# A change to a kernel

A Trainium2 kernel in raw Bass. Each change is traced through the code before it is run; then its result is given, and at the end why.

## The inputs

From the reference program:

~~~python
D_MODEL = 1024
BATCH = 1
SEQ = 512
DEPTH = 2
ROPE_THETA = 10000.0
QBLOCK = 128
NORM_EPS = 1e-6
NEG_INF = -1e30
MLA_HEADS = 8
MLA_Q_LORA = 384
MLA_KV_LORA = 256
MLA_NOPE = 64
MLA_ROPE = 32
MLA_V = 64
SWA_HEADS = 8
SWA_KV_HEADS = 2
SWA_HD = 64
SWA_WINDOW = 128
DIFF_HEADS = 4
DIFF_HD = 64
FOX_HEADS = 8
FOX_HD = 64
FORGET_BIAS_MEAN = 3.0
EVEN_WIDTH = MLA_HEADS * MLA_V + SWA_HEADS * SWA_HD
ODD_WIDTH = DIFF_HEADS * 2 * DIFF_HD + FOX_HEADS * FOX_HD
EVEN_SPLITS = [MLA_Q_LORA, MLA_KV_LORA, MLA_ROPE, SWA_HEADS * SWA_HD,
               SWA_KV_HEADS * SWA_HD, SWA_KV_HEADS * SWA_HD, EVEN_WIDTH]
ODD_SPLITS = [DIFF_HEADS * 2 * DIFF_HD, DIFF_HEADS * 2 * DIFF_HD, DIFF_HEADS * 2 * DIFF_HD,
              FOX_HEADS * FOX_HD, FOX_HEADS * FOX_HD, FOX_HEADS * FOX_HD, FOX_HEADS, ODD_WIDTH]
EVEN_IN = sum(EVEN_SPLITS)
ODD_IN = sum(ODD_SPLITS)
DEPTH_2 = 1
HEAD_DIM = D_MODEL // 16
NSA_HEADS = 6
NSA_KV_GROUPS = 2
CMP_BLOCK = 32
CMP_STRIDE = 16
def setup_inputs(seed=0):
    out = dict(first_inputs(seed))
    for name, value in second_inputs(seed + 1).items():
        if name != "x":
            out[name + "_2"] = value
    return out
def setup_inputs(seed=0):
    import zlib
    import numpy as np
    out = dict(_drawn_inputs(seed))
    spreads = {}
    factors = {'b_ada': 2.783,
     'g_pre': 4.689,
     'g_post': 5.957,
     'ev_q_norm': 8.0,
     'ev_kv_norm': 8.0,
     'ev_sinks': 8.0,
     'od_subln': 8.0,
     'cmp_pos_2': 8.0,
     'w_ck1_2': 4.346,
     'w_ck2_2': 4.326,
     'hg_norm_w_2': 5.814,
     'rel_bias_2': 4.435}
    for name, (base, spread) in spreads.items():
        noise = np.random.default_rng([zlib.crc32(name.encode()), seed]).standard_normal(out[name].shape)
        drawn = base * np.exp(spread * noise) if base else spread * noise
        out[name] = jnp.asarray(drawn.astype(out[name].dtype))
    for name, factor in factors.items():
        out[name] = (out[name] * factor).astype(out[name].dtype)
    return out
~~~

## The kernel

This version passes the check below. Parts that the changes do not touch are left out, as marked.

~~~python
from contextlib import ExitStack
import math
import numpy as np
import concourse.bass as bass
from concourse import mybir
F32 = mybir.dt.float32
ALU = mybir.AluOpType
ACT = mybir.ActivationFunctionType
AX = mybir.AxisListType
P = 128
D = 1024
S = 512
T = S // P
KT = D // P
NEG = -1e30
QL, KVL, RD = 384, 256, 32
NH = 8
MN = 64
MQ = MN + RD
# ... lines 20 to 44 left out
def constants():
# ... lines 46 to 60 left out
    for l in range(NLEV - 1):
        h = 1 << l
        lev.append((s // (2 * h) == t // (2 * h)) & (s % (2 * h) < h) & (t % (2 * h) >= h))
    lev.append(s == t)
# ... lines 65 to 77 left out
GATES = [("gate0", 1, 0), ("gate0", 0, 1), ("gate0", 1, 1), ("gate0", 0, 2), ("gate0", 1, 2), ("gate0", 0, 3),
         ("gate0", 1, 3)]
FILLERS = [
    [(("w", "gate0", 0), []), (("w", "gate0", 1), [])]
# ... lines 82 to 109 left out
def filler_schedule(L):
    names = [t for _, tiles in FILLERS[L] for t in tiles]
    counts, done = [], []
    for n, steps in SPREAD[L]:
        mine, names = names[:n], names[n:]
        ends, total = [], 0
        for t in mine:
            total += UNITS.get(t[0], KT)
            ends.append((total, t))
        at = 0
        for k in range(1, steps + 1):
            upto = total * k // steps
            counts.append(upto - at)
            done.append([t for e, t in ends if at < e <= upto])
            at = upto
    assert not names
    return counts, done
def pr_plan():
    jobs, chunks = [], []
    def chunk(name, names):
        if name not in chunks:
            chunks.append(name)
# ... lines 132 to 139 stand in the diff
        for i in LEFT[L]:
            jobs.extend(next_input(L + 1, i))
    def fillers(L):
        for name, tiles in FILLERS[L]:
            chunk(name, tiles)
    jobs.append(("cols",))
    for c in range(4):
        if c == 3:
            jobs.extend(("hT", 0, k) for k in range(HT_FIRST))
        chunk(("ada", 0, c), [("adas", 0, c)])
        jobs.append(("adac", 0, c))
    jobs.extend(("hT", 0, k) for k in range(HT_FIRST, KT))
    chunk(("w", "cq"), [("cq", i) for i in range(T)])
# ... lines 153 to 165 stand in the diff
    def with_transposes(a, b, ahead=()):
        u = []
        for i in range(T):
            if i == T - 1:
                u.extend(ahead)
            u.append((a, i))
# ... lines 172 to 180 stand in the diff
    chunk(("w", "dk"), with_transposes("dk", "dkT"))
    chunk(("w", "dv"), [("dv", i) for i in range(T)])
    jobs.extend([("gate1", 0, 0), ("gate1", 0, 1)])
    fillers(1)
    last_tile(1)
    chunk(("w", "kvc"), [("vs", i) for i in range(T - 1)] + next_input(2, T - 1)
          + [("kc",), ("vc",), ("ks",), ("vs", T - 1)])
    chunk(("w", "kw"), [("kw",)] + [("vwg", i) for i in range(T)])
    chunk(("w", "nq"), [("nq", m) for m in range(3)])
    chunk(("w", "ck1"), [("ckh",)])
    chunk(("w", "cv1"), [("cvh",)])
    jobs.extend([("kcT",), ("vcT", 0), ("vcT", 1), ("nz", 0)])
    fillers(2)
    chunks.extend([("wo", 2, 0), ("wo", 2, 1)])
    for c in range(T + 1):
        if c < T - 1:
            jobs.append(("kbT", c))
        if c:
            jobs.extend([("mT", 2, c - 1, 0), ("mT", 2, c - 1, 1), ("y", 2, c - 1, 0), ("y", 2, c - 1, 1)])
        if c < T - 1:
            jobs.append(("st", c))
    chunk_end[("wo", 2, 0)] = chunk_end[("wo", 2, 1)] = len(jobs)
    return jobs, chunks, chunk_end
# ... lines 204 to 206 left out
def attention_plan(L):
    groups = []
    if L == 0:
        for i in range(T):
            groups.append(("mla", i, [[("mla", h, i)] for h in range(NH)]))
            groups.append(("swa", i, [[("swa", h, i)] for h in row_halves(NH)]))
    elif L == 1:
        groups += [("dif", i, [[("dif", 2 * h, i), ("dif", 2 * h + 1, i)] for h in range(DH)]) for i in range(T)]
        groups += [("fox", i, [[("fox", h, i)] for h in range(NH)]) for i in range(T)]
# ... lines 216 to 222 left out
def ring_slots(chunks):
    slots, turn, kept = {}, 0, {}
    for c in chunks:
# ... lines 226 to 233 left out
        if c[:2] == ("w", "gate0"):
# ... lines 235 to 241 left out
LOOK = 2
_CONSTS = ["cos_head", "sin_head", "cos_lat", "sin_lat", "causal", "strict", "window", "ident",
           "levels", "cmp_ok", "onehot_r"]
def two_block_kernel(nc, A, C, out):
    jobs, chunks, chunk_end = pr_plan()
    prn = {name: n for n, name in enumerate(jobs)}
    beside = {t for L in range(3) for _, tiles in FILLERS[L] for t in tiles}
    beside |= {("gate0", 0, 0), ("gate1", 0, 0), ("gate1", 0, 1), ("nz", 0)}
    bank_of, nth, per_bank, turn = [], [], [0] * 8, [0, 0]
    for name in jobs:
# ... lines 252 to 255 left out
        bank_of.append(b)
        nth.append(per_bank[b])
    with ExitStack() as ctx:
# ... lines 259 to 275 left out
        tok = sb("tok", [P, T, D])
# ... lines 277 to 284 left out
        cosh_ = trig[:, 0:256].rearrange("p (i d) -> p i d", i=T)
        sinh_ = trig[:, 256:512].rearrange("p (i d) -> p i d", i=T)
# ... lines 287 to 304 left out
        sink = sb("sink", [P, 2, NH])
# ... lines 306 to 312 left out
        rsum = sb("rsum", [P, 16, NH])
        nmax = sb("nmax", [P, 16, NH])
        esink = sb("esink", [P, 16, NH])
        fbias = sb("fbias", [NH, 1])
# ... lines 317 to 332 left out
        a0 = carve([("mqT", (NH, S), MQ), ("mkT", (NH, S), MQ), ("mV", (T, NH * MN), P),
                    ("sqT", (4, S), P), ("skT", (S,), P), ("sV", (T, P), P), ("krr", (T, RD), P),
                    ("cqT", (3, S), P), ("ckvT", (2, S), P)])
        a1 = carve([("dqT", (DH, S), P), ("dkT", (DH, S), P), ("dV", (T, 512), P),
                    ("fqT", (NH, S), MN + 2), ("fkT", (NH, S), MN + 2), ("fV", (T, 512), P)])
# ... lines 338 to 347 left out
        onehot_r = arena[0:33, 17024:17664]
        tbl = arena[0:33, 17664:17664 + NSH]
        blk = {"k": stage[:, 0:992].rearrange("p (c n) -> p c n", c=16),
               "v": stage[:, 1024:1024 + 992].rearrange("p (c n) -> p c n", c=16)}
        Y = [arena[:, o:o + NLEV * 384].rearrange("p (l m t) -> p l m t", l=NLEV, m=3)
             for o in (0, 2688)]
        slot = ring_slots(chunks)
        spare = ring[:, slot["w", "hi"], :]
        qb = [v.rearrange("p (m t) -> p m t", m=3) for v in (arena[:, 5376:5760], spare[:, 2048:2432])]
        kb = [v.rearrange("p (m t) -> p m t", m=3) for v in (arena[:, 5760:6144], spare[:, 2432:2816])]
        att_all = spare[:, 2816:3328]
        att = [att_all[:, 256 * n:256 * n + 256].rearrange("p (r t) -> p r t", r=2) for n in range(2)]
        ybuf2 = spare[:, 0:2048].rearrange("p (b n) -> p b n", b=2)
        kbT = arena[:, 6144:6528]
        dec = [arena[:, 6528 + 4 * r:6531 + 4 * r] for r in range(2)]
        state = arena[:, 6656:7040].rearrange("p (m e) -> p m e", m=3)
        hgnorm = arena[:, 17600:17984]
        gm = stage[:, 0:2 * GW].rearrange("p (r n) -> p r n", r=2)
        levels = grow[:, 0:GW]
        lng = arena[:, 7680:8704]
        lnb = arena[:, 8704:9728]
        cqn = stage[:, 0:1536].rearrange("p (i n) -> p i n", i=T)
# ... lines 370 to 375 stand in the diff
        gpost = arena[:, 14464:15488]
        strip_sums = [arena[:, 15488:16000], arena[:, 17408:17920]]
        grows = [arena[:, 16384:17408], grow]
        zm = stage[:, 0:1024].rearrange("p (b n) -> p b n", b=2)
        pb = stage[:, 1024:3072].rearrange("p (b n) -> p b n", b=NP)
        frow = arena[0:NH, 16384:16896]
        nfrow = arena[0:NH, 16896:17408]
        pr_done = sem("pr_done")
        pr_free = [sem(f"pr_free{i}") for i in range(8)]
        w_in = [sem(f"w_in{i}") for i in range(RING)]
        v_in = sem("v_in")
        x_in = sem("x_in")
        c_in = sem("c_in")
        oh_in = sem("oh_in")
        row_in = sem("row_in")
        l1_in = sem("l1_in")
        l2_in = sem("l2_in")
        hg_in = sem("hg_in")
        ln_in = sem("ln_in")
        frow_in = sem("frow_in")
        rel_out = sem("rel_out")
        rep_out = sem("rep_out")
# ... lines 398 to 447 left out
        po_v = sem("po_v")
        po_e = sem("po_e")
        plan = [attention_plan(L) for L in range(3)]
        s_no, v_no, g_no, last_v = {}, {}, {}, {}
        s_units, v_units = [], []
        for L in range(3):
            for g, (kind, i, vus) in enumerate(plan[L]):
                for j, sus in enumerate(vus):
                    v_no[L, g, j] = len(v_units)
                    for su in sus:
                        s_no[su] = len(s_units)
                        s_units.append((L, g, su, len(v_units)))
                    v_units.append((L, g, j, sus))
                g_no[L, g] = len(g_no)
                last_v[L, g] = len(v_units) - 1
        post_no = {}
        for v, e in enumerate(v_units):
            if e[3][0][0] in ("dif", "cmp"):
                post_no[v] = len(post_no)
        def steps(L):
            mine = [v for v, e in enumerate(v_units) if e[0] == L]
            s_all = [s for s, e in enumerate(s_units) if e[0] == L]
# ... lines 470 to 476 stand in the diff
                nxt = max(nxt, upto + 1)
                yield v, v_units[v], new
        def score_operands(su):
            kind, h, i = su
            q = slice(i * P, i * P + P)
            nk = (i + 1) * P
            tail = slice(S - nk, S)
            if kind == "mla":
                return a0["mqT"][:, h, q], a0["mkT"][:, h, 0:nk], causal[:, tail], MQ ** -0.5, nk
            if kind == "swa":
                r, j = 64 * (h // 4), h % 4
                k0 = max(i - 1, 0) * P
                return (a0["sqT"][r:r + 64, j, q], a0["skT"][r:r + 64, k0:nk],
                        window[:, 256 - (nk - k0):256], MN ** -0.5, nk - k0)
            if kind == "dif":
                r = 64 * (h % 2)
                return (a1["dqT"][r:r + 64, h // 2, q], a1["dkT"][r:r + 64, h // 2, 0:nk],
                        causal[:, tail], MN ** -0.5, nk)
            if kind == "fox":
                return a1["fqT"][:, h, q], a1["fkT"][:, h, 0:nk], causal[:, tail], 1.0, nk
            r, m = 64 * (h // HPG), h % HPG
            if kind == "cmp":
# ... lines 499 to 504 left out
        def value_blocks(su):
            kind, h, i = su
            if kind == "mla":
                return [a0["mV"][:, k, h * 64:h * 64 + 64] for k in range(i + 1)]
            if kind == "swa":
                r = 64 * (h // 4)
                return [a0["sV"][:, k, r:r + 64] for k in range(max(i - 1, 0), i + 1)]
# ... lines 512 to 521 left out
        def take(eng, name):
            p = prn[name]
            eng.wait_ge(pr_done, p + 1)
            return JB[bank_of[p]]
        def drained(eng, name):
            p = prn[name]
            for b in range(8):
                got = [q for q in range(max(0, p - 15), p + 1) if bank_of[q] == b]
                if got:
                    eng.wait_ge(pr_free[b], nth[got[-1]])
        def banks_back(eng, name):
            for b in range(2, 8):
                last = [q for q in range(prn[name] + 1) if bank_of[q] == b][-1]
                eng.wait_ge(pr_free[b], nth[last])
# ... lines 536 to 538 left out
        def used(eng, name):
            eng.wait_ge(pr_done, prn[name] + 1)
# ... lines 541 to 544 left out
        def chunk_parts(name):
# ... lines 546 to 553 left out
            if n in ("uq", "ukv"):
                w = A["ev_w_uq"][0] if n == "uq" else A["ev_w_ukv"][0]
# ... lines 556 to 562 left out
            at = {"cq": (ev, 0, 384), "ckv": (ev, 384, 288), "sq": (ev, 672, 512), "skv": (ev, 1184, 256),
# ... lines 564 to 568 left out
            elif n == "gate0":
# ... lines 570 to 577 left out
        for name in (("gate0", 0, 0), ("gate1", 0, 0), ("gate1", 0, 1), ("nz", 0)):
# ... lines 579 to 592 left out
        def _(sp):
            for n, c in enumerate(chunks):
# ... lines 595 to 597 left out
                if c == ("w", "gate0", 0):
                    used(sp, ("ukv", T - 1, 1))
                    sp.dma_start(bgate, rows(A["b_ada"], D, 2 * D)).then_inc(row_in, 16)
                    sp.dma_start(gpost, rows(A["g_post"], D)).then_inc(row_in, 16)
                    drained(sp, ("relrow", 1))
                    sp.dma_start(one, relrow).then_inc(rel_out, 16)
                if c == ("ada", 1, 4):
                    drained(sp, ("adag", 0, 1))
# ... lines 606 to 626 left out
        def _(pe):
# ... lines 628 to 635 left out
            def weights(c):
                pe.wait_ge(w_in[slot[c]], w_val[c])
                return w_view[c]
# ... lines 639 to 642 left out
            def token_major(name, W, i, c0, n, src=hT, K=KT):
                b = begin(name)
                contract(b[:, 0:n], lambda k: src[:, k, i * P:i * P + P], lambda k: W[:, k, c0:c0 + n],
                         K).then_inc(pr_done, 1)
            def feature_major(name, W, c0, m=P):
                b = begin(name)
                contract(b[0:m, :], lambda k: W[:, k, c0:c0 + m], lambda k: hT[:, k, :], KT).then_inc(pr_done, 1)
            def transposes(name, srcs, m=P):
                b = begin(name)
                for j, s in enumerate(srcs):
                    tr = pe.transpose(b[0:m, j * P:j * P + P], s, ident[:, :])
                tr.then_inc(pr_done, 1)
            FEATURE = {"fq": P, "fk": P, "ff": NH, "sbq": P, "sbk": P, "hf": P, "hq": P}
# ... lines 656 to 667 left out
            def tile_matmuls(name):
                kind = name[0]
                if kind in ("mT", "hT"):
# ... lines 671 to 675 left out
                    rows_ = x if name[:2] == ("hT", 2) else tok
# ... lines 677 to 682 left out
                W = None if kind in ("adac", "adag") else weights(("wo", L, h) if kind == "y" else chunk_of[name])
# ... lines 684 to 699 left out
                if kind == "adas":
                    w = P // STRIPS
                    for k in range(KT):
                        j = k % STRIPS
                        mm = pe.matmul(b[w * j:w * j + w, :], cond[:, k:k + 1].to_broadcast([P, w]), W[:, k, :],
# ... lines 705 to 710 left out
                for k in range(KT):
                    w = W[:, k, :]
# ... lines 713 to 723 left out
            def whole_tile(name):
                for _ in tile_matmuls(name):
                    pass
            def make_hT(upto=KT, first=0):
                for k in range(first, upto):
                    if k == 0:
                        pe.wait_ge(xn_s, T)
                    transposes(("hT", 0, k), [tok[:, i, k * P:k * P + P] for i in range(T)])
                if upto == KT:
                    drained(pe, ("hT", 0, KT - 1))
            def attention(L):
# ... lines 735 to 755 left out
                for r, (v, (_, g, j, sus), new) in enumerate(steps(L)):
                    for s in new:
                        if s_units[s][2] == ("fox", 0, 0):
                            drained(pe, ("fv", T - 1))
                            pe.wait_ge(frow_in, 32 * NH)
                        if s_units[s][2] == ("sb", 0, 0):
                            drained(pe, ("sbvz", T - 1))
# ... lines 763 to 788 left out
            def output_tile(i):
                for g in range(2):
                    b = begin(("mT", 2, i, g))
                    for j in range(4):
                        if (g, j) == (0, 0):
                            pe.wait_ge(hof, i + 1)
                        tr = pe.transpose(b[:, j * P:j * P + P], tok[:, i, (4 * g + j) * P:(4 * g + j + 1) * P],
# ... lines 796 to 799 left out
                drained(pe, ("mT", 2, i, 1))
                for h in range(2):
                    W = weights(("wo", 2, h))
                    b = begin(("y", 2, i, h))
                    for k in range(KT):
                        mm = pe.matmul(b[:, :], hT[:, k, i * P:i * P + P], W[:, k, :], start=(k == 0), stop=(k == KT - 1))
# ... lines 806 to 808 left out
            def last_tile(L):
# ... lines 810 to 813 left out
                for name in finish_tile(L, T - 1):
                    whole_tile(name)
                for i in LEFT[L]:
                    for name in next_input(L + 1, i):
                        whole_tile(name)
# ... lines 819 to 823 left out
            for c in range(4):
                if c == 3:
                    make_hT(upto=HT_FIRST)
                W = weights(("ada", 0, c))
                b = begin(("adas", 0, c))
                w = P // STRIPS
                for k in range(KT):
                    j = k % STRIPS
                    mm = pe.matmul(b[w * j:w * j + w, :], cond[:, k:k + 1].to_broadcast([P, w]), W[:, k, :],
                                   start=(k < STRIPS), stop=(k >= KT - STRIPS))
                mm.then_inc(pr_done, 1)
                freed(pe, ("adas", 0, c))
                b = begin(("adac", 0, c))
                for m in range(4):
                    mm = pe.matmul(b[:, m:m + 1], (d1, d2)[c % 2][:, m * P:m * P + P], pick[:, :],
                                   start=True, stop=True)
                mm.then_inc(pr_done, 1)
            make_hT(first=HT_FIRST)
            W = weights(("w", "cq"))
            for i in range(T):
                token_major(("cq", i), W, i, 0, 384)
            W = weights(("w", "ckv"))
            for i in range(T):
                token_major(("ckv", i), W, i, 0, 288)
            pe.wait_ge(oh_in, 32)
            pe.wait_ge(pool_seq, 2)
            for r in range(2):
# ... lines 851 to 862 stand in the diff
                W = weights(("w", w))
                for i in range(T + 1):
# ... lines 865 to 870 stand in the diff
                            transposes((tr_name, i - 1, g),
                                       [tile[:, (i - 1) % 2, (4 * g + j) * MQ:(4 * g + j + 1) * MQ] for j in range(4)], MQ)
            def roped(name, n, nt, tile):
                W = weights(("w", name[0]))
                for i in range(T + 1):
                    if name[0] == "dq" and i < T:
                        if i == T - 1:
                            for job in next_input(1, i):
                                whole_tile(job)
# ... lines 880 to 892 stand in the diff
            roped(("dk", "dkT"), 512, 4, rtok)
            W = weights(("w", "dv"))
            for i in range(T):
                token_major(("dv", i), W, i, 0, 512)
            whole_tile(("gate1", 0, 0))
            whole_tile(("gate1", 0, 1))
            banks_back(pe, ("gate1", 0, 1))
            attention(1)
            last_tile(1)
            W = weights(("w", "kvc"))
            for i in range(T - 1):
                input_ready(2, i)
                token_major(("vs", i), W, i, 384, P)
            for job in next_input(2, T - 1):
                whole_tile(job)
            input_ready(2, T - 1)
            for n, name in enumerate((("kc",), ("vc",), ("ks",))):
                feature_major(name, W, n * P)
            token_major(("vs", T - 1), W, T - 1, 384, P)
            pe.wait_ge(l2_in, 16 * N_L2)
            W = weights(("w", "kw"))
            feature_major(("kw",), W, 0)
            for i in range(T):
                token_major(("vwg", i), W, i, P, 146)
            W = weights(("w", "nq"))
            for m in range(3):
                feature_major(("nq", m), W, m * P)
            for n, name in (("k", "ckh"), ("v", "cvh")):
                W = weights(("w", f"c{n}1"))
                pe.wait_ge(blk_s, 1 if n == "k" else 2)
                b = begin((name,))
                contract(b[:, 0:NG * NC], lambda k: W[:, k, :], lambda k: blk[n][:, k, :], 16).then_inc(pr_done, 1)
            drained(pe, ("cvh",))
# ... lines 926 to 931 left out
            whole_tile(("nz", 0))
            pe.wait_ge(rel_in, 16)
            banks_back(pe, ("nz", 0))
            attention(2)
            drained(pe, ("hi", T - 1))
# ... lines 937 to 940 left out
            for c in range(T):
# ... lines 942 to 965 left out
                def outputs(m):
                    n = c * HP + m
                    if m == 0:
                        if c >= 2:
                            pe.wait_ge(hof, c - 1)
                        if c > 0:
                            drained(pe, ("st", c - 1))
# ... lines 973 to 998 left out
                if c < T - 1:
                    drained(pe, ("kbT", c))
# ... lines 1001 to 1008 left out
        def _(act):
            seen = Ticks()
            def link(ins):
                n = seen.next("act_seq")
                ins.then_inc(act_seq, 1)
                act.wait_ge(act_seq, n)
# ... lines 1015 to 1017 left out
            def release(ins, name):
                p = prn[name]
                give(ins, pr_free[bank_of[p]], nth[p])
# ... lines 1021 to 1024 left out
            def copy(dst, src, scale=1.0):
                return act.activation(dst, src, ACT.Copy, scale=scale)
# ... lines 1027 to 1035 left out
            def exp_neg(name, n):
                t = (t1, t2)[len(gates_seen) % 2][:, 0:n]
                gates_seen.append(name)
# ... lines 1039 to 1042 left out
            def heads(v, j=4):
                return v.rearrange("p (j t) -> p j t", j=j)
# ... lines 1045 to 1050 left out
            def input_half(L, i):
# ... lines 1052 to 1055 left out
                if L == 2:
                    ins = copy(hT[:, 0:4, t], heads(b[:, :]))
# ... lines 1058 to 1064 left out
            def mixed_half(L, i):
                b = take(act, ("mT", L, i, 0))
                release(copy(hT[:, 0:4, i * P:i * P + P], heads(b[:, :])), ("mT", L, i, 0))
            def result_half(L, i):
                b = take(act, ("y", L, i, 0))
                release(copy(tok[:, i, 0:512], b[:, :]), ("y", L, i, 0))
# ... lines 1071 to 1079 left out
            def tile_done(name):
                kind = name[0]
                if kind in ("gate0", "gate1"):
# ... lines 1083 to 1087 left out
                elif kind == "ff":
                    act.wait_ge(ff_b, 1)
                    link(act.activation(d2[0:NH, :], d2[0:NH, :], ACT.Exp))
                    say(act.activation(d2[0:NH, :], d2[0:NH, :], ACT.Ln, bias=1.0), ff_a, "ff_a")
                    act.wait_ge(frow_s, 1)
                    act.wait_ge(pool_seq, 4)
                    for h in range(NH):
                        act.dma_start(a1["fqT"][MN + 1:MN + 2, h, :], frow[h:h + 1, :]).then_inc(frow_in, 16)
                        act.dma_start(a1["fkT"][MN:MN + 1, h, :], nfrow[h:h + 1, :]).then_inc(frow_in, 16)
                elif kind == "fq":
                    m = name[1]
                    b = take(act, name)
                    link(copy(a1["fqT"][0:MN, 2 * m, :], b[0:MN, :], MN ** -0.5))
                    release(copy(a1["fqT"][0:MN, 2 * m + 1, :], b[MN:P, :], MN ** -0.5), name)
                elif kind in ("sbq", "sbk"):
                    b = take(act, name)
                    release(copy(a2[kind][:, name[1], :], b[:, :], MN ** -0.5 if kind == "sbq" else 1.0), name)
                elif kind == "hq":
                    b = take(act, name)
                    release(copy(a2["hq"][:, name[1], :], b[:, :]), name)
                elif kind == "hf":
                    chains.append(forget_tile(name[1]))
# ... lines 1110 to 1115 left out
                elif kind == "y":
                    chains.append(residual_chain(*name[1:3]))
            chains = []
            def forget_tile(m):
                key, u = a2["key"][:, m, :], a2["b"][:, m, :]
                b = take(act, ("hf", m))
                release(copy(a2["hq"][:, m, :], b[:, :]), ("hf", m))
# ... lines 1123 to 1130 left out
            def attention(L):
# ... lines 1132 to 1144 left out
                for r_, (v, (_, g, j, sus), new) in enumerate(steps(L)):
                    for s in new:
# ... lines 1147 to 1155 left out
                        if su[0] == "sb":
# ... lines 1157 to 1161 left out
                            pending.append(s)
# ... lines 1163 to 1169 left out
                    if s_units[-1][0] == L and s_no[sus[-1]] + LOOK >= len(s_units) - 1:
# ... lines 1171 to 1177 left out
                    give(copy(pts[0:r, v % 2, 0:w], PT[v % 2][0:r, 0:w]), pt_ev[v % 2], v // 2 + 1)
# ... lines 1179 to 1195 left out
            def output_tile(i):
                drained(act, ("y", 2, i, 1))
                yb = ybuf2[:, i % 2, :]
                say(act.activation(tok[:, i, :], yb, ACT.Copy, accum_out=ss[:, 0:1]), sq_s, "sq_s")
                hear(mean_s, "mean_s")
                say(act.activation(tok[:, i, :], yb, ACT.Square, bias=lam[:, 7:8], accum_out=ss[:, 0:1]), sq_s, "sq_s")
                rsqrt()
            def last_tile(L):
# ... lines 1204 to 1212 left out
                say(act.activation(stage[:, 0:D], tok[:, i, :], ACT.Square, accum_out=ss[:, 0:1]), sq_s, "sq_s")
# ... lines 1214 to 1229 left out
            for dst, name in ((cosh_, "cos_head"), (sinh_, "sin_head"), (cosl, "cos_lat"), (sinl, "sin_lat")):
                act.dma_start(dst[:, :, :], C[name].rearrange("(i p) d -> p i d", p=P)).then_inc(c_in, 16)
            act.dma_start(causal[:, :], C["causal"]).then_inc(c_in, 16)
            act.dma_start(window[:, :], C["window"]).then_inc(c_in, 16)
            act.dma_start(sink[:, 0, :], rows(A["ev_sinks"], NH)).then_inc(c_in, 16)
            act.dma_start(lamr[:, :, :], bass.AP(A["od_lambda"].tensor, 0, [[0, P], [64, 4], [1, 64]])).then_inc(c_in, 16)
            act.dma_start(subln[:, :], rows(A["od_subln"], 2 * MN)).then_inc(c_in, 16)
            act.dma_start(fbias[:, :], A["od_forget_bias"].rearrange("o h -> h o"),
                          allow_slow_non_contiguous=True).then_inc(c_in, 16)
            rsqrt(T)
            hT_even()
            for i in range(T):
                token_square(("cq", i), QL)
            for i in range(T):
                token_square(("ckv", i), KVL)
            for name, nk, dst, g in (("cqT", 3, a0["cqT"], qn), ("ckvT", 2, a0["ckvT"], kvn)):
                for i in range(T):
                    b = take(act, (name, i))
                    for k in range(nk):
                        ins = act.activation(dst[:, k, i * P:i * P + P], b[:, k * P:k * P + P], ACT.Copy,
                                             scale=g[:, k:k + 1])
                        if k < nk - 1:
# ... lines 1252 to 1257 stand in the diff
            for i in range(T):
                if i >= 2:
                    used(act, ("mkT", i - 2, 1))
                for g in range(2):
                    b = take(act, ("ukv", i, g))[:, :].rearrange("p (h d) -> p h d", h=4)
                    kt = ktok[:, i % 2, 384 * g:384 * g + 384].rearrange("p (h d) -> p h d", h=4)
                    link(copy(kt[:, :, 0:MN], b[:, :, 0:MN]))
# ... lines 1265 to 1273 stand in the diff
            tile_done(("gate0", 0, 0))
            attention(0)
            last_tile(0)
            for n in ("dq", "dk"):
                for i in range(T):
                    if n == "dq" and i == 2:
                        input_half(1, T - 1)
                    b = take(act, (n + "T", i))
                    release(copy(a1[n + "T"][:, :, i * P:i * P + P], heads(b[:, :])), (n + "T", i))
            for i in range(T):
                b = take(act, ("dv", i))
                release(copy(a1["dV"][:, i, :], b[:, :]), ("dv", i))
            act.wait_ge(lam_a, 1)
            say(act.activation(lam[:, 2:4], lam[:, 0:2], ACT.Exp), lam_b, "lam_b")
            tile_done(("gate1", 0, 0))
            tile_done(("gate1", 0, 1))
            attention(1)
            act.wait_ge(ob_free, g_no[1, len(plan[1]) - 1] + 1)
            act.dma_start(a2["ck2"], A["w_ck2_2"][0]).then_inc(l2_in, 16)
            act.dma_start(a2["cv2"], A["w_cv2_2"][0]).then_inc(l2_in, 16)
            act.dma_start(a2["cmpok"], C["cmp_ok"].rearrange("(i p) n -> p i n", p=P)).then_inc(l2_in, 16)
            act.dma_start(causal[:, :], C["strict"]).then_inc(l2_in, 16)
            last_tile(1)
            for i in range(T - 1):
                b = take(act, ("vs", i))
                release(copy(a2["vs"][:, i, :], b[:, 0:P]), ("vs", i))
# ... lines 1300 to 1303 left out
            for n, dst in (("k", kvC["k"]), ("v", kvC["v"])):
                b = take(act, (n + "c",))
                for g in range(NG):
                    link(copy(dst[0:MN, g, :], b[MN * g:MN * g + MN, :]))
                    ins = copy(dst[MN:P, g, 0:S - 1], b[MN * g:MN * g + MN, 1:S])
# ... lines 1309 to 1312 left out
            release(copy(a2["ksT"], b[:, :]), ("ks",))
            b = take(act, ("vs", T - 1))
            release(copy(a2["vs"][:, T - 1, :], b[:, 0:P]), ("vs", T - 1))
            b = take(act, ("kw",))
            release(copy(a2["kwT"], b[:, :]), ("kw",))
            for i in range(T):
                exp_neg(("vwg", i), 18)
            for m in range(3):
                b = take(act, ("nq", m))
                release(copy(a2["nqT"][:, m, :], b[:, :], MN ** -0.5), ("nq", m))
# ... lines 1323 to 1331 left out
            for c in range(T + 1):
                if c < T - 1:
                    b = take(act, ("kbT", c))
                    if c:
                        used(act, ("st", c - 1))
                    release(copy(kbT, b[:, 0:384]), ("kbT", c))
                if c:
                    b = take(act, ("mT", 2, c - 1, 0))
                    release(copy(hT[:, 0:4, (c - 1) * P:c * P], heads(b[:, :])), ("mT", 2, c - 1, 0))
# ... lines 1341 to 1348 left out
        def _(pool):
# ... lines 1350 to 1358 left out
            drained(pool, ("adag", 1, 1))
            pool.memset(a1["fqT"][MN:MN + 2, :, :], 1.0).then_inc(pool_seq, 1)
            pool.memset(a1["fkT"][MN:MN + 2, :, :], 1.0).then_inc(pool_seq, 1)
            def tt(dst, a, b, op):
                return pool.tensor_tensor(dst, a, b, op)
# ... lines 1364 to 1405 left out
            drained(pool, ("hq", 2))
            operands(0)
            used(pool, ("hi", T - 1))
# ... lines 1409 to 1418 left out
        def _(dve):
            seen = Ticks()
            def link(ins):
                n = seen.next("dve_seq")
                ins.then_inc(dve_seq, 1)
                dve.wait_ge(dve_seq, n)
# ... lines 1425 to 1427 left out
            def release(ins, name):
                p = prn[name]
                give(ins, pr_free[bank_of[p]], nth[p])
# ... lines 1431 to 1434 left out
            def tt(dst, a, b, op):
                return dve.tensor_tensor(dst, a, b, op)
# ... lines 1437 to 1451 left out
            def square_sum(i):
                link(dve.tensor_tensor_reduce(out=tok[:, i, :], in0=x[:, i, :], in1=x[:, i, :], scale=1.0,
                                              scalar=0.0, op0=ALU.mult, op1=ALU.add,
                                              accum_out=lam_ss[:, i:i + 1]))
            def normalise(L):
                rsqrt(lam_ss[:, 0:T], T, D, EPS)
                for i in range(T):
                    say(ts(tok[:, i, :], x[:, i, :], rr[:, i:i + 1], ALU.mult), xn_s, "xn_s")
            def normalise_tile(i):
                rsqrt(lam_ss[:, i:i + 1], 1, D, EPS)
                say(ts(tok[:, i, :], x[:, i, :], rr[:, 0:1], ALU.mult), xn_s, "xn_s")
# ... lines 1463 to 1466 left out
            def result_half(L, i):
                b = take(dve, ("y", L, i, 1))
                release(dve.tensor_copy(tok[:, i, 512:1024], b[:, :]), ("y", L, i, 1))
# ... lines 1470 to 1487 left out
            def residual_chain(L, i):
                c, yb = slice(6 + i % 2, 7 + i % 2), tok[:, i, :]
# ... lines 1490 to 1511 left out
            def modulation(L, c):
                b = take(dve, ("adac", L, c))
                if c == 0 and L:
                    drained(dve, ("hT", L - 1, KT - 1))
# ... lines 1516 to 1524 left out
            def rope(dst, src, nh, w, cos, sin):
                h = w // 2
                a = d1[:, 0:nh * w].rearrange("p (n w) -> p n w", n=nh)
                b = d2[:, 0:nh * w].rearrange("p (n w) -> p n w", n=nh)
                link(tt(a, src, spread(cos, nh), ALU.mult))
                link(tt(b[:, :, 0:h], src[:, :, h:w], spread(sin[:, 0:h], nh), ALU.mult))
                link(tt(b[:, :, h:w], src[:, :, 0:h], spread(sin[:, h:w], nh), ALU.mult))
                return a, b
# ... lines 1533 to 1540 left out
            def sigmoid(name, c0, n):
                b = take(dve, name)
                t = (t1, t2)[len(gates_seen) % 2]
                gates_seen.append(name)
                say(ts(t[:, 0:n], b[:, c0:c0 + n], -SIG_CLAMP, ALU.max), sil_c, "sil_c")
                return b, t
            def silu(name, c0, n, dst):
                b, t = sigmoid(name, c0, n)
                late.append((name, dst, b[:, c0:c0 + n], t[:, 0:n]))
# ... lines 1550 to 1554 left out
            def tile_done(name):
                kind, i = name[0], name[-1]
                if kind in ("gate0", "gate1"):
                    silu(name, 0, 512, tok[:, i, 512 * name[1]:512 * name[1] + 512])
# ... lines 1559 to 1573 left out
                elif kind == "ff":
                    b = take(dve, name)
                    link(ts(d1[0:NH, :], b[0:NH, :], fbias[:, 0:1], ALU.add))
                    say(stt(d2[0:NH, :], d1[0:NH, :], -1.0, d1[0:NH, :], ALU.mult, ALU.min), ff_b, "ff_b")
                    hear(ff_a, "ff_a")
                    link(stt(d3[0:NH, :], d1[0:NH, :], 0.0, d2[0:NH, :], ALU.min, ALU.subtract))
                    release(dve.tensor_tensor_scan(frow, d3[0:NH, :], d3[0:NH, :], 0.0, ALU.add, ALU.bypass), name)
# ... lines 1581 to 1588 left out
                elif kind == "nz":
                    silu(name, 0, 384, tok[:, i, 0:384])
                elif kind == "sbvz":
                    b = take(dve, name)
                    link(dve.tensor_copy(a2["sbv"][:, i, :], b[:, 0:256]))
                    silu(name, 256, 256, tok[:, i, 384:640])
# ... lines 1595 to 1597 left out
                elif kind == "hz":
                    silu(name, 0, 384, tok[:, i, 640:1024])
                elif kind == "hf":
                    chains.append(forget_tile(i))
# ... lines 1602 to 1606 left out
                elif kind == "y" and i == 1:
                    result_half(*name[1:3])
                    chains.append(residual_chain(*name[1:3]))
                    next(chains[-1])
            def forget_tile(m):
                f, key, u, v = a2["hq"][:, m, :], a2["key"][:, m, :], a2["b"][:, m, :], a2["hgt"][:, 0:S]
                yield
                drained(dve, ("hf", m))
# ... lines 1615 to 1633 left out
            def finish_group(L, g, part=0):
# ... lines 1635 to 1638 left out
                if kind in ("mla", "swa", "fox"):
                    den = rsum[:, row, :]
                    if kind == "swa":
                        link(tt(fr[:, 0:NH], den, esink[:, row, :], ALU.add))
                        den = fr[:, 0:NH]
                    link(dve.reciprocal(fr[:, 0:NH], den))
                    o = d1[:, :].rearrange("p (h d) -> p h d", h=NH)
                    link(tt(o, ob[:, :].rearrange("p (h d) -> p h d", h=NH), widen(fr[:, 0:NH], MN), ALU.mult))
                    dst = tok[:, i, 0:512] if kind == "mla" else tok[:, i, 512:1024]
                    give(tt(dst, dst, d1[:, :], ALU.mult), ob_free, no + 1)
                elif kind == "dif" and part == 0:
                    link(dve.reciprocal(fr[:, 0:DH], rsum[:, row, 0:NH:2]))
# ... lines 1651 to 1656 left out
                    late_group.append((L, g))
                elif kind == "dif":
# ... lines 1659 to 1662 left out
                    dst = tok[:, i, 0:512]
                    give(tt(dst, dst, d1[:, :], ALU.mult), ob_free, no + 1)
                elif kind == "sb":
                    dst = tok[:, i, 384:640]
                    give(tt(dst, dst, ob[:, 0:256], ALU.mult), ob_free, no + 1)
                else:
# ... lines 1669 to 1675 left out
                    else:
# ... lines 1677 to 1680 left out
                        else:
                            link(tt(acc, acc, d2[:, 0:384], ALU.add))
                            dst = tok[:, i, 0:384]
                            give(tt(dst, dst, acc, ALU.mult), ob_free, no + 1)
            def attention(L):
# ... lines 1686 to 1718 left out
                for r_, (v, (_, g, j, sus), new) in enumerate(steps(L)):
                    if r_:
                        finish_weights(v, g, sus)
                    for s in new:
# ... lines 1723 to 1731 left out
                        if su[0] == "sb":
                            give(tt(z, SC[s % 2][:, 0:n], mask, ALU.add), masked, s + 1)
                            stick_tail()
                            pending.append(s)
# ... lines 1736 to 1740 left out
                    if s_units[-1][0] == L and s_no[sus[-1]] + LOOK >= len(s_units) - 1:
# ... lines 1742 to 1752 left out
            def last_tile(L):
                i = T - 1
                yb = tok[:, i, :]
# ... lines 1756 to 1794 left out
            dve.wait_ge(c_in, 16 * N_C)
            link(ts(sink[:, 1, :], sink[:, 0, :], -1.0, ALU.mult))
            for n in range(2):
                ins = dve.tensor_tensor_reduce(out=lamr[:, 2 * n, :], in0=lamr[:, 2 * n, :], in1=lamr[:, 2 * n + 1, :],
                                               scale=1.0, scalar=0.0, op0=ALU.mult, op1=ALU.add,
                                               accum_out=lam[:, n:n + 1])
                if n == 0:
                    link(ins)
                else:
                    say(ins, lam_a, "lam_a")
            link(ts(subln[:, :], subln[:, :], 1.0 - LAM_INIT, ALU.mult))
            hT_odd()
            for i in range(T):
                _, ins = norm_tile(("cq", i), i, QL, cqn[:, i, :])
                release(ins, ("cq", i))
            for i in range(T):
                b, ins = norm_tile(("ckv", i), i, KVL, ckvn[:, i, :])
                link(ins)
                kr = b[:, KVL:KVL + RD].rearrange("p (n w) -> p n w", n=1)
                u, w = rope(None, kr, 1, RD, cosl[:, i, :], sinl[:, i, :])
                release(tt(a0["krr"][:, i:i + 1, :], u, w, ALU.add), ("ckv", i))
            for r in range(2):
                b = take(dve, ("relrow", r))
# ... lines 1818 to 1823 stand in the diff
                    qt = qtok[:, i % 2, 384 * g:384 * g + 384].rearrange("p (h w) -> p h w", h=4)
                    link(dve.tensor_copy(qt[:, :, 0:MN], b[:, :, 0:MN]))
                    u, w = rope(None, b[:, :, MN:MQ], 4, RD, cosl[:, i, :], sinl[:, i, :])
                    release(tt(qt[:, :, MN:MQ], u, w, ALU.add), ("uq", i, g))
            for i in range(T):
                for g in range(2):
# ... lines 1830 to 1847 stand in the diff
                b = take(dve, ("skv", i))
                link(dve.tensor_copy(a0["sV"][:, i, :], b[:, P:2 * P]))
                u, w = rope(None, b[:, 0:P].rearrange("p (n w) -> p n w", n=2), 2, MN, cosh_[:, i, :], sinh_[:, i, :])
                release(tt(rktok[:, i % 2, :].rearrange("p (n w) -> p n w", n=2), u, w, ALU.add), ("skv", i))
            tile_done(("gate0", 0, 0))
            finish_gates()
            attention(0)
            last_tile(0)
            for n in ("dq", "dk"):
                for i in range(T):
                    if i >= 2:
                        used(dve, (n + "T", i - 2))
                    if n == "dq" and i == 2:
                        input_half(1, T - 1)
                    b = take(dve, (n, i))[:, :].rearrange("p (n w) -> p n w", n=NH)
                    if n == "dk" and i < 2:
                        used(dve, ("dqT", i + 2))
                    u, w = rope(None, b, NH, MN, cosh_[:, i, :], sinh_[:, i, :])
                    release(tt(rtok[:, i % 2, :].rearrange("p (n w) -> p n w", n=NH), u, w, ALU.add), (n, i))
            hear(lam_b, "lam_b")
            link(tt(lam[:, 4:5], lam[:, 3:4], lam[:, 2:3], ALU.subtract))
            link(ts(lam[:, 5:6], lam[:, 4:5], -LAM_INIT, ALU.add))
# ... lines 1870 to 1885 left out
            drained(dve, ("vc",))
# ... lines 1887 to 1916 left out
            used(dve, ("hi", T - 1))
# ... lines 1918 to 1935 left out
            for c in range(T):
# ... lines 1937 to 1965 left out
                dst = tok[:, c, 640:1024]
# ... lines 1967 to 2028 left out
~~~

## The check

Each version is built for the chip and then run in the instruction-level simulator with its race detector on. The run must end, and the outputs must be finite and agree with the reference within bounds. A version can fail by a data race, a semaphore race, a deadlock, NaN or inf, wrong values, a read of memory that it has not written, or a refusal by the build. The simulator fills memory that was never written with NaN and refuses most reads of bytes that still belong to an earlier tile.

## Change 1, to the kernel above

~~~diff
--- before.py
+++ after.py
@@ -132,8 +132,6 @@
         jobs.extend(names)
         chunk_end[name] = len(jobs)
     chunk_end = {}
-    def transposes(name):
-        jobs.extend((name, i) for i in range(T))
     def last_tile(L):
         jobs.extend(finish_tile(L, T - 1))
         chunk_end[("wo", L, 0)] = chunk_end[("wo", L, 1)] = len(jobs)
@@ -153,13 +151,15 @@
     chunk(("w", "ckv"), [("ckv", i) for i in range(T)])
     jobs.append(("relrow", 0))
     jobs.append(("relrow", 1))
-    transposes("cqT")
-    transposes("ckvT")
+    chunk(("w", "sq"), [("sq", 0)] + [("cqT", i) for i in range(T)] + [("sq", 1)] + [("ckvT", i) for i in range(T)]
+          + [("sqT", 0), ("sq", 2), ("sqT", 1), ("sq", 3), ("sqT", 2)])
     for w, t in (("uq", "mqT"), ("ukv", "mkT")):
         u = []
         for i in range(T + 1):
             if i < T:
                 u += [(w, i, 0), (w, i, 1)]
+            if (w, i) == ("uq", 0):
+                u.append(("sqT", T - 1))
             if i >= 1:
                 u += [(t, i - 1, 0), (t, i - 1, 1)]
         chunk(("w", w), u)
@@ -172,9 +172,9 @@
             if i >= 1:
                 u.append((b, i - 1))
         return u + [(b, T - 1)]
-    chunk(("w", "sq"), with_transposes("sq", "sqT"))
-    chunk(("w", "skv"), with_transposes("skv", "skT"))
+    chunk(("w", "skv"), with_transposes("skv", "skT")[:-1])
     jobs.append(("gate0", 0, 0))
+    jobs.append(("skT", T - 1))
     fillers(0)
     last_tile(0)
     chunk(("w", "dq"), with_transposes("dq", "dqT", next_input(1, T - 1)))
@@ -370,6 +370,7 @@
         ckvn = stage[:, 1536:2560].rearrange("p (i n) -> p i n", i=T)
         qtok = stage[:, 0:1536].rearrange("p (b n) -> p b n", b=2)
         ktok = stage[:, 1536:3072].rearrange("p (b n) -> p b n", b=2)
+        sqtok = tok[:, 0, :].rearrange("p (b n) -> p b n", b=2)
         rtok = stage[:, 0:1024].rearrange("p (b n) -> p b n", b=2)
         rktok = stage[:, 1024:1280].rearrange("p (b n) -> p b n", b=2)
         bgate = arena[:, 13440:14464]
@@ -470,7 +471,7 @@
             nxt = s_all[0]
             for v in mine:
                 need = s_no[v_units[v][3][-1]]
-                upto = min(need + LOOK, s_all[-1])
+                upto = min(need + (1 if v == mine[0] and L != 1 else LOOK), s_all[-1])
                 if upto % 2 == 0 and s_units[upto][2][0] in SIDE_BY_SIDE:
                     upto += 1
                 new = list(range(nxt, upto + 1))
@@ -851,12 +852,22 @@
                 b = begin(("relrow", r))
                 pe.matmul(b[0:NSH, 0:320], tbl, onehot_r[:, 320 * r:320 * r + 320],
                           start=True, stop=True).then_inc(pr_done, 1)
+            W = weights(("w", "sq"))
+            def swa_transposes(i):
+                drained(pe, ("sq", i))
+                transposes(("sqT", i), [sqtok[:, i % 2, k * P:k * P + P] for k in range(4)])
+            token_major(("sq", 0), W, 0, 0, 512)
             for i in range(T):
                 if i == 0:
                     drained(pe, ("ckv", T - 1))
                 transposes(("cqT", i), [cqn[:, i, k * P:k * P + P] for k in range(3)])
+            token_major(("sq", 1), W, 1, 0, 512)
             for i in range(T):
                 transposes(("ckvT", i), [ckvn[:, i, k * P:k * P + P] for k in range(2)])
+            for i in range(T - 1):
+                swa_transposes(i)
+                if i + 2 < T:
+                    token_major(("sq", i + 2), W, i + 2, 0, 512)
             drained(pe, ("ckvT", T - 1))
             for w, src, K, n, tr_name, tile in (("uq", a0["cqT"], 3, 384, "mqT", qtok),
                                                 ("ukv", a0["ckvT"], 2, 512, "mkT", ktok)):
@@ -865,6 +876,8 @@
                     if i < T:
                         for g in range(2):
                             token_major((w, i, g), W, i, n * g, n, src, K)
+                    if (w, i) == ("uq", 0):
+                        swa_transposes(T - 1)
                     if i >= 1:
                         drained(pe, (w, i - 1, 1))
                         for g in range(2):
@@ -880,13 +893,13 @@
                         input_ready(1, i)
                     if i < T:
                         token_major((name[0], i), W, i, 0, n)
+                    if i == T and name[0] == "skv":
+                        whole_tile(("gate0", 0, 0))
                     if i >= 1:
                         drained(pe, (name[0], i - 1))
                         transposes((name[1], i - 1), [tile[:, (i - 1) % 2, k * P:k * P + P] for k in range(nt)])
-            roped(("sq", "sqT"), 512, 4, rtok)
             roped(("skv", "skT"), 256, 1, rktok)
-            whole_tile(("gate0", 0, 0))
-            banks_back(pe, ("gate0", 0, 0))
+            banks_back(pe, ("skT", T - 1))
             attention(0)
             last_tile(0)
             roped(("dq", "dqT"), 512, 4, rtok)
@@ -1252,6 +1265,9 @@
                             link(ins)
                     release(ins, (name, i))
             for i in range(T):
+                b = take(act, ("sqT", i))
+                release(copy(a0["sqT"][:, :, i * P:i * P + P], heads(b[:, :])), ("sqT", i))
+            for i in range(T):
                 for g in range(2):
                     b = take(act, ("mqT", i, g))
                     release(copy(a0["mqT"][:, 4 * g:4 * g + 4, i * P:i * P + P], heads(b[0:MQ, :])), ("mqT", i, g))
@@ -1265,9 +1281,6 @@
                     link(copy(kt[:, :, MN:MQ], spread(a0["krr"][:, i, :], 4)))
                     mv = a0["mV"][:, i, 256 * g:256 * g + 256].rearrange("p (h d) -> p h d", h=4)
                     release(copy(mv, b[:, :, MN:2 * MN]), ("ukv", i, g))
-            for i in range(T):
-                b = take(act, ("sqT", i))
-                release(copy(a0["sqT"][:, :, i * P:i * P + P], heads(b[:, :])), ("sqT", i))
             for i in range(T):
                 b = take(act, ("skT", i))
                 release(copy(a0["skT"][:, i * P:i * P + P], b[:, 0:P]), ("skT", i))
@@ -1818,6 +1831,18 @@
                 release(dve.tensor_copy(relrow[:, 320 * r:320 * r + 320], b[0:NSH, 0:320]), ("relrow", r))
             for i in range(T):
                 if i >= 2:
+                    used(dve, ("sqT", i - 2))
+                b = take(dve, ("sq", i))[:, :].rearrange("p (n w) -> p n w", n=NH)
+                u, w = rope(None, b, NH, MN, cosh_[:, i, :], sinh_[:, i, :])
+                dst = sqtok[:, i % 2, :].rearrange("p (j v d) -> p v j d", j=4, v=2)
+                four = lambda z: z.rearrange("p (v j) d -> p v j d", v=2)
+                for kv in range(2):
+                    ins = tt(dst[:, kv, :, :], four(u)[:, kv, :, :], four(w)[:, kv, :, :], ALU.add)
+                    if kv == 0:
+                        link(ins)
+                release(ins, ("sq", i))
+            for i in range(T):
+                if i >= 2:
                     used(dve, ("mqT", i - 2, 1))
                 for g in range(2):
                     b = take(dve, ("uq", i, g))[:, 0:384].rearrange("p (h w) -> p h w", h=4)
@@ -1830,18 +1855,6 @@
                     b = take(dve, ("mkT", i, g))
                     release(dve.tensor_copy(a0["mkT"][:, 4 * g:4 * g + 4, i * P:i * P + P],
                                             b[0:MQ, :].rearrange("p (j t) -> p j t", j=4)), ("mkT", i, g))
-            for i in range(T):
-                if i >= 2:
-                    used(dve, ("sqT", i - 2))
-                b = take(dve, ("sq", i))[:, :].rearrange("p (n w) -> p n w", n=NH)
-                u, w = rope(None, b, NH, MN, cosh_[:, i, :], sinh_[:, i, :])
-                dst = rtok[:, i % 2, :].rearrange("p (j v d) -> p v j d", j=4, v=2)
-                four = lambda z: z.rearrange("p (v j) d -> p v j d", v=2)
-                for kv in range(2):
-                    ins = tt(dst[:, kv, :, :], four(u)[:, kv, :, :], four(w)[:, kv, :, :], ALU.add)
-                    if kv == 0:
-                        link(ins)
-                release(ins, ("sq", i))
             for i in range(T):
                 if i >= 2:
                     used(dve, ("skT", i - 2))
~~~

### Trace

1. Hunks in order.
- `pr_plan`: the helper `transposes` goes. Chunk `("w","sq")` moves ahead of `uq`, with `cqT` and `ckvT` inside its job list. `("sqT", 3)` goes inside the `uq` jobs. `("skT", 3)` goes after `("gate0",0,0)`.
- New view `sqtok` over `tok[:, 0, :]`, two halves of 512.
- `steps`: the first value unit of layers 0 and 2 looks one score ahead instead of two.
- PE: matching order; `gate0` runs inside `roped(("skv","skT"))`; `banks_back` is keyed on `("skT", 3)`.
- ACT: the `sqT` copies move before the `mqT` loop position.
- DVE: the `sq` rope moves before `uq`, writing `sqtok` instead of `rtok`.

2. Does the PE order equal the job order? `begin` takes bank and count from `prn`, and `take` waits `pr_done` for p + 1, so a mismatch would be fatal.
Jobs: relrow 0,1; sq0; cqT0–3; sq1; ckvT0–3; sqT0, sq2, sqT1, sq3, sqT2; uq(0,0), uq(0,1), sqT3; uq(1,0), uq(1,1), mqT(0,0), mqT(0,1).
PE: `token_major(("sq", 0)...)`, cqT0–3, `("sq", 1)`, ckvT0–3. Then `for i in range(T - 1)`: i=0 gives sqT0, sq2; i=1 gives sqT1, sq3; i=2 gives sqT2, with 4 < 4 false. In the uq loop at i=0, two uq tiles and then `swa_transposes(T - 1)`. At i=1, the uq pair and then mqT 0. The sequences are identical.

3. The tail. `with_transposes("skv","skT")` yields skv0, skv1, skT0, skv2, skT1, skv3, skT2, skT3; `[:-1]` drops skT3. Then gate0, skT3. PE at i=4 for `skv` skips `token_major`, runs `whole_tile(("gate0", 0, 0))`, then drains skv3 and transposes skT3. This matches. The `dq` and `dk` calls fail the new `name[0] == "skv"` test and stay as they were.

4. Can the sq ring deadlock? DVE: sq0 and sq1 have no wait; sq2 has `used(dve, ("sqT", 0))`; sq3 has `used(dve, ("sqT", 1))`. PE sqT0 needs `drained(("sq",0))`: sq0 plus older jobs (ckv, relrow), which DVE handles first. sqT1 needs sq1, and the jobs up to it include cqT0–3, which ACT copies without needing any sq. sqT2 needs sq2, which needs only sqT0, already issued. sqT3 needs sq3, which needs sqT1. Every wait points to an earlier job.

5. Does the consumer order on ACT and DVE agree? ACT: cqT, ckvT, sqT0–3, mqT, then ukv. sqT3 precedes mqT(0,0) in the jobs. DVE: ckv, relrow 0,1, sq0–3, uq, then mkT. uq(0,0) is issued before sqT3, but DVE reaches uq only after sq3, and sq3 waits only on sqT1. On PE, uq(0,1) needs its bank back. The picking lines 252 to 255 are left out; with eight banks in turn that would be ckvT2's, and ACT releases it without waiting on uq. No cycle.

6. gate0 before skT3: ACT drains skT0–3 and only then does `tile_done(("gate0",0,0))`; DVE finishes skv3 first. PE: gate0 needs no later job, `drained(("skv",3))` covers jobs up to skv3 and so excludes gate0, and skT3 follows. Could `begin(skT3)` need gate0's bank, which is released after ACT passes skT3? gate0 is in `beside`, which has its own turn counter, and `banks_back` covers only banks 2 to 7. That fits `beside` tiles being in 0 and 1, though the choosing lines are unseen. On one common counter the two, as adjacent jobs, would not share a bank either.

7. `sqtok` against earlier users of `tok[:, 0, :]`. The layer-0 `hT` transposes read `tok[:, i, ...]`. DVE first writes `sqtok` after `take(dve, ("sq", 0))`, that is after `pr_done` from a PE matmul behind all hT transposes. The Trainium skill (TensorE page) says matmuls start and complete in program order, and a transpose is a matmul, so those reads are over. DVE's own `normalise` writes came earlier with `say`.

8. `sqtok` against later users. `silu` of `("gate0",0,0)` targets `tok[:, 0, 0:512]`, the half used by sq0 and sq2. Its last reader is sqT2, issued before gate0; DVE starts from `take` of gate0. Half 1's last reader is sqT3, also earlier; `("gate0",1,0)` is a later filler. Rewrites inside the ring: sq2 over sq0 is held by `used(sqT0)`, sq3 over sq1 by `used(sqT1)`. Both halves are written in full before reading: kv 0 and 1 over v, four j, 64 d, which is 512 columns. PE's read is closed by `drained(("sq", i))`, whose increment is on the second add; the first add is `link`ed.

9. Does removing the `rtok` use for sq leave a stage hazard? `cqn` and `qtok` share stage 0:1536. qtok's first write follows `take(uq(0,0))`, after the cqT transposes. sq no longer touches stage, so cqn and ckvn survive until transposed. `rktok` at 1024:1280 overlies qtok half 1, last read by mqT3, before skv0's `pr_done`. `ktok` over `ckvn` is written by ACT after `take(ukv)`, behind ckvT.

10. Rope scratch d1 and d2 at full 512 width, before uq: the last PE readers of d1 and d2 are the layer-0 `adac` jobs, long done. cosh_ and sinh_ are covered by the `c_in` wait, earlier on DVE. The scratch of `token_square` is left out, but its sums precede the ckv norms in DVE order.

11. `a0["sqT"]` is now written earlier. If carved in sequence it lies at 10240 to 12288 of the arena, clear of onehot_r and tbl at 17024 up, and of strip_sums. Nothing printed for that time overlaps it.

12. Weight ring: the chunk order follows job order, `slot` is computed from `chunks`, and `chunk_end` of sq is after sqT2, later than its last weight read. The skv end before gate0 means a gate0 load cannot wait on gate0. The slot rules are left out. The bgate and gpost loads still wait for ukv(3,1), after all cqT and ckvT reads.

13. `steps`, layer 0: was [0,1,2],[3],[4]; now v=0 needs 0, upto 1, new [0,1]; v=1 needs 1, upto 3, new [2,3]; v=2 gives [4]. The maximum look-ahead is unchanged, so no P buffer is reused sooner. The swa pairing at v=6: upto 8, even, becomes 9 as before. DVE runs `finish_weights(v)` before the new scores when r_ > 0: any score it needs at v=1 must be in the first batch, and score 1 is.
For layer 2 that requires unit 1 to end by need + 1, true of units with one score. Its plan, lines 216 to 222, is left out. Layer 1, whose dif units take two scores, is excluded.

14. `banks_back(pe, ("skT", T - 1))` waits for the last release in each of banks 2 to 7 up to skT3. That covers mqT, mkT, mV, sqT, sV and skT before attention reads them.

15. No fault stands. The riskiest new access is DVE writing `sqtok` over `tok[:, 0, :]`, closed by `take(dve, ("sq", i))` behind the hT transposes and by `used(dve, ("sqT", i - 2))`. The remaining doubt is the unseen layer-2 unit sizes (a deadlock if unit 1 held two scores) and the left-out slot and bank rules. The forecast is a pass.

Verdict before the run: it passes the check (chance of passing: 83 in 100).

### Result

The version passed the check. It also gave the right result on a Trainium2 chip.

## Why change 1 passed

A near version deadlocked:

~~~text
DeadlockException: Deadlock detected!
simulate(): machine quiescent with 12 timeline(s) still parked — deadlock:
  Core 0: ACT waits for DVE, DVE waits for ACT.
  Core 0: ACT is stuck at I-5889 (EventSemaphore, just before kernel.py:1177): masked (Sem155) is 67 and must be >= 68. DVE I-11319 (ISA, kernel.py:1751) would add 1, but comes 5 instructions after I-9165, where DVE is stuck; 148 more instructions would add to it.
  Core 0: DVE is stuck at I-9165 (Reciprocal, kernel.py:1717): p_done (Sem156) is 67 and must be >= 68. ACT I-5890 (Activation, kernel.py:1177) would add 1, but comes 1 instruction after I-5889, where ACT is stuck; 148 more instructions would add to it.
[cut]
~~~

From that version to this one:

~~~diff
--- before.py
+++ after.py
@@ -472,5 +472,5 @@
             for v in mine:
                 need = s_no[v_units[v][3][-1]]
-                upto = min(need + (LOOK if v > mine[0] else 1), s_all[-1])
+                upto = min(need + (1 if v == mine[0] and L != 1 else LOOK), s_all[-1])
                 if upto % 2 == 0 and s_units[upto][2][0] in SIDE_BY_SIDE:
                     upto += 1
~~~

The easiest place to break is the shortened first batch in `steps`. On DVE, for `r_ > 0`, `finish_weights(v, g, sus)` stands before the loop that masks that step's new scores. So the first batch must already hold every score of the second value unit that `finish_weights` waits for.

Layer 0 has 32 `mla` and 32 `swa` scores, so layer 1 starts at score 64. Its first `dif` unit is 64 and 65, its second 66 and 67. The near version's first batch ended at 65 + 1 = 66. That leaves `masked` at 67, as the message says; 66 is even, so the pairing line would have moved the end to 67 if `dif` were in `SIDE_BY_SIDE`, whose contents are left out, and the message shows that it did not. DVE then sits at a Reciprocal waiting for `p_done` 68, the exponential of score 67; ACT waits for `masked` 68, the mask of score 67, which DVE issues later. Each waits for the other. The message names both semaphores and instructions; that the Reciprocal belongs to `finish_weights` is likely, its body being left out.

`1 if v == mine[0] and L != 1 else LOOK` keeps LOOK = 2 in layer 1, so the batch reaches 67. In layer 0 units hold one score: the batch 0, 1 already covers unit 1. The rule comes from the code, confirmed by the message.

The trace in hindsight. Step 13 decided it: it set the order of `finish_weights` against the new scores, saw that two-score units need more look-ahead, and noted that layer 1 is excluded.

Step 4 is loose in "sqT2 needs sq2, which needs only sqT0": `drained` before sqT2 waits for the last release in each bank among sq2 and the 15 jobs before it, and those jobs include ckvT, cqT and sq1. All are earlier jobs, so its conclusion stands.

Steps 5, 6, 12 and 13 lean on left-out bank choice, slot rules, `SIDE_BY_SIDE` and the layer-2 plan. The pass settles in the simulator that no deadlock or race follows from these, layer 2's first units included; the chip run settles its result.

To carry over. When a change shortens the look-ahead of a score/value pipeline, check for each layer that the first batch holds every score of the second value unit if an engine finishes that unit before issuing the next scores.
